# Transformer block with gated linear recurrence, biased attention and SwiGLU FFN

A Trainium2 kernel in Tile, and a series of changes to it. Each change is traced through the code, then its result is given.

The kernel runs one block over 256 tokens: 14 `w_in` column blocks feed a recurrent branch and an attention branch, sigmoid gates from eight more merge them, and an output projection and a feed-forward stage follow. `product` streams each 512-row chunk of a weight block by DMA into a `raw` tile, splits it into `hi` and `lo` on ScalarE and VectorE, and issues three matmuls per 128-row slice of the chunk and row half into two PSUM banks. Inside every product `tick()` advances generators (`hgrn_mix`, `attention`, `transpose_split` and others), so that their small steps fall between the large matmuls. Activations live in 4 KiB `t4` tiles of the pool `big`, short-lived vectors in `t2`, and small PSUM results in `bank`. Semaphores are derived from the tile accesses, and a tile whose pool is full waits for the release of an earlier tile of its tag.

## The inputs

The reference program's inputs, by name, type and shape:

~~~text
x: float32 [1, 256, 2048]
w_in: float32 [1, 2048, 11264]
b_gate: float32 [1, 4096]
norm_mix: float32 [1, 2048]
norm_ffn: float32 [1, 2048]
hgrn_lb_logits: float32 [2, 1024]
hgrn_out_gain: float32 [1, 1024]
q_gain: float32 [1, 128]
k_gain: float32 [1, 128]
rel_bias: float32 [1, 8, 191]
w_proj_a: float32 [1, 1024, 2048]
w_proj_b: float32 [1, 1024, 2048]
w_out: float32 [1, 2048, 2048]
w_ffn_in: float32 [1, 2048, 11264]
w_ffn_out: float32 [1, 5632, 2048]
~~~

## The kernel

This version passes the check below.

~~~python
from contextlib import ExitStack
import numpy as np
import concourse.bass as bass
import concourse.tile as tile
from concourse import mybir
from concourse.masks import make_identity
from concourse._compat import with_exitstack
F32 = mybir.dt.float32
F32R = mybir.dt.float32r
U32 = mybir.dt.uint32
AF = mybir.ActivationFunctionType
ALU = mybir.AluOpType
AX = mybir.AxisListType
P = 128
T = 256
D = 2048
KD = D // P
DFF = 5632
NJ = DFF // 512
EPS = 1e-6
LEVELS = (64, 32, 16, 8, 4, 2, 1)
NEG = -1e30
LN_MIN = 2.0 ** -64
C_NM, C_NF, C_LB, C_OG, C_QG, C_KG = 0, 16, 32, 48, 56, 57
NPAR = 58
PREP_AHEAD = 500
N_WARM = 5
@with_exitstack
def block_kernel(ctx: ExitStack, tc: tile.TileContext, x, x_t, w_in, w_pa, w_pb, w_out, w_fi, w_fo,
                 params, b_gate, bias, masks, out):
    nc = tc.nc
    cpool = ctx.enter_context(tc.tile_pool(name="cpool", bufs=1))
    wraw_p = ctx.enter_context(tc.tile_pool(name="wraw", bufs=5))
    whi_p = ctx.enter_context(tc.tile_pool(name="whi", bufs=4))
    wlo_p = ctx.enter_context(tc.tile_pool(name="wlo", bufs=4))
    big = ctx.enter_context(tc.tile_pool(name="big", bufs=33))
    small = ctx.enter_context(tc.tile_pool(name="small", bufs=4))
    t2_p = ctx.enter_context(tc.tile_pool(name="t2", bufs=5))
    mm = ctx.enter_context(tc.tile_pool(name="mm", bufs=4, space=bass.MemoryType.PSUM))
    aux = ctx.enter_context(tc.tile_pool(name="aux", bufs=4, space=bass.MemoryType.PSUM))
    uid = [0]
    def nm(s):
        uid[0] += 1
        return f"{s}_{uid[0]}"
    def t4(shape, s, dt=F32):
        return big.tile(shape, dt, tag="t4", name=nm(s))
    def t_small(shape, s):
        return small.tile(shape, F32, tag=s, name=nm(s))
    def t2(shape, s):
        return t2_p.tile(shape, F32, tag="t2", name=nm(s))
    def bank(shape):
        return aux.tile(shape, F32, tag="bank", name=nm("bank"))
    ident = cpool.tile([P, P], F32, tag="ident", name="ident")
    make_identity(nc, ident)
    neg_half = cpool.tile([P, 8], F32, tag="neg_half", name="neg_half")
    nc.gpsimd.memset(neg_half, -0.5)
    nc.scalar.preload_act_table(AF.Exp)
    warm = cpool.tile([P, 512], F32, tag="warm", name="warm")
    nc.vector.memset(warm, 0.0)
    warm_ps = aux.tile([P, 512], F32, tag="bank", name="warm_ps")
    for _ in range(N_WARM):
        nc.tensor.matmul(warm_ps[:, 0:256], lhsT=warm[:, 0:P], rhs=warm[:, 0:256], start=True,
                         stop=True)
    def rsqrt_mean(dst, ss, n):
        w = ss.shape[-1]
        ms = t_small([P, 8], "ms")
        nc.vector.tensor_scalar(ms[:, :w], ss, 1.0 / n, EPS, ALU.mult, ALU.add)
        nc.gpsimd.tensor_tensor(out=dst, in0=ms[:, :w], in1=neg_half[:, :w], op=ALU.pow)
    running = []
    def tick():
        for g in list(running):
            if next(g, None) is None:
                running.remove(g)
    def start(g):
        running.append(g)
    def drain():
        while running:
            tick()
    first_block = [0]
    def fetch(w, nb, kc, n=4, pinned=False):
        raw = wraw_p.tile([P, 4, 512], F32, tag="raw", name=nm("raw"))
        for k in range(0, 4, n):
            sl = slice(k, k + n)
            d = nc.sync.dma_start(out=raw[:, sl, :], in_=w[nb, kc, :, sl, :])
            if pinned:
                tc.keep_in_program_order(d)
        return raw
    def load_weights(w, nb, kc, n=2, raw=None):
        raw = fetch(w, nb, kc) if raw is None else raw
        res = []
        for hf in range(2):
            src = raw[:, 2 * hf:2 * hf + 2, :]
            hi = whi_p.tile([P, 2, 512], F32R, tag="hi", name=nm("whi"))
            lo = wlo_p.tile([P, 2, 512], F32R, tag="lo", name=nm("wlo"))
            for k in range(0, 2, n):
                sl = slice(k, k + n)
                nc.scalar.copy(hi[:, sl, :], src[:, sl, :])
                nc.vector.tensor_tensor(out=lo[:, sl, :], in0=src[:, sl, :],
                                        in1=hi[:, sl, :].bitcast(F32), op=ALU.subtract)
            res += [(hi[:, 0, :], lo[:, 0, :]), (hi[:, 1, :], lo[:, 1, :])]
        return res
    def product(w, nb, n_chunks, act, prologue=None, last=False):
        ps = [mm.tile([P, 512], F32, tag="mm", name=nm("mm")) for _ in range(2)]
        for kc in range(n_chunks):
            if prologue is not None:
                ws = load_weights(w, nb, kc, 1 if kc < 2 else 2, prologue(kc))
            else:
                with tc.high_priority(offset=min(PREP_AHEAD, tc.cur_priority - first_block[0])):
                    ws = load_weights(w, nb, kc)
            order = [(k4, m) for k4 in range(4) for m in range(2)]
            if last and kc == n_chunks - 1:
                order = [(k4, m) for m in range(2) for k4 in range(4)]
            for n, (k4, m) in enumerate(order):
                wh, wl = ws[k4]
                ah, al = act(kc * 4 + k4, m)
                nc.tensor.matmul(ps[m], lhsT=ah, rhs=wh, start=kc == 0 and k4 == 0, stop=False)
                nc.tensor.matmul(ps[m], lhsT=ah, rhs=wl, start=False, stop=False)
                nc.tensor.matmul(ps[m], lhsT=al, rhs=wh, start=False,
                                 stop=kc == n_chunks - 1 and k4 == 3)
                if n % 4 == 3:
                    tick()
        return ps
    def split_tiles(s):
        return (t4([P, 4, T], s + "h", F32R), t4([P, 4, T], s + "l", F32R))
    def transpose_pair(nat, pair):
        pt = bank([P, 2, T])
        for j in range(2):
            c = (2 * pair + j) * P
            for m in range(2):
                nc.tensor.transpose(out=pt[:, j, m * P:(m + 1) * P], in_=nat[:, m, c:c + P],
                                    identity=ident)
        return pt
    def transpose_split_pair(nat, pair, hi, lo, gain=None):
        pt = transpose_pair(nat, pair)
        if gain is None:
            sl = slice(2 * pair, 2 * pair + 2)
            nc.scalar.copy(hi[:, sl, :], pt)
            nc.vector.tensor_tensor(out=lo[:, sl, :], in0=pt, in1=hi[:, sl, :].bitcast(F32),
                                    op=ALU.subtract)
            return
        for j in range(2):
            k = 2 * pair + j
            nc.scalar.activation(hi[:, k, :], pt[:, j, :], AF.Copy, scale=gain[:, k:k + 1])
            nc.vector.scalar_tensor_tensor(out=lo[:, k, :], in0=pt[:, j, :],
                                           scalar=gain[:, k:k + 1],
                                           in1=hi[:, k, :].bitcast(F32),
                                           op0=ALU.mult, op1=ALU.subtract)
    def transpose_split(nat, hi, lo, gain=None, wait=2):
        for _ in range(wait):
            yield 1
        for pair in range(2):
            transpose_split_pair(nat, pair, hi, lo, gain)
            yield 1
    def picker(tiles):
        def act(k, m):
            hi, lo = tiles[k // 4]
            return hi[:, k % 4, m * P:(m + 1) * P], lo[:, k % 4, m * P:(m + 1) * P]
        return act
    par = cpool.tile([P, NPAR], F32, tag="par", name="par")
    xs = []
    xT = []
    ss_x = cpool.tile([P, 2, 4], F32, tag="ss_x", name="ss_x")
    r1 = cpool.tile([P, 2], F32, tag="r1", name="r1")
    def sumsq_block(src, ss, c):
        for m in range(2):
            junk = t2([P, 512], "junk")
            nc.scalar.activation(junk, src[:, m, :], AF.Square, accum_out=ss[:, m, c:c + 1])
    def rstd_rows(ss, r):
        tot = t_small([P, 8], "tot")
        nc.vector.tensor_reduce(out=tot[:, 0:2], in_=ss, axis=AX.X, op=ALU.add)
        rsqrt_mean(r, tot[:, 0:2], D)
    x_v = x.rearrange("(m p) d -> p m d", p=P)
    def x_block(c):
        xt = t4([P, 4, T], "xt")
        with tc.high_priority():
            for i in range(0, 4, 2 if c == 0 else 4):
                sl = slice(i, i + (2 if c == 0 else 4))
                tc.keep_in_program_order(
                    nc.sync.dma_start(out=xt[:, sl, :], in_=x_t[c, :, sl, :]))
                if c == 0 and i == 0:
                    tc.keep_in_program_order(nc.sync.dma_start(out=par, in_=params))
            raw = fetch(w_in, 2, c, 1 if c < 2 else 2, pinned=True)
        hi, lo = split_tiles("xT")
        xT.append((hi, lo))
        for k in range(4):
            g = par[:, C_NM + 4 * c + k:C_NM + 4 * c + k + 1]
            nc.scalar.activation(hi[:, k, :], xt[:, k, :], AF.Copy, scale=g)
            nc.vector.scalar_tensor_tensor(out=lo[:, k, :], in0=xt[:, k, :], scalar=g,
                                           in1=hi[:, k, :].bitcast(F32), op0=ALU.mult,
                                           op1=ALU.subtract)
        if c == 3:
            with tc.high_priority():
                for i in range(4):
                    xn = t4([P, 2, 512], "x")
                    tc.keep_in_program_order(
                        nc.sync.dma_start(out=xn, in_=x_v[:, :, i * 512:(i + 1) * 512]))
                    xs.append(xn)
        return raw
    act_x = picker(xT)
    ps_f0 = product(w_in, 2, 4, act_x, prologue=x_block)
    first_block[0] = tc.cur_priority
    for c in range(4):
        sumsq_block(xs[c], ss_x, c)
    rstd_rows(ss_x, r1)
    msk = cpool.tile([P, len(LEVELS), 64], F32, tag="msk", name="msk")
    tc.keep_in_program_order(nc.sync.dma_start(out=msk, in_=masks))
    seg = t4([P, 4 * T], "seg")
    nc.gpsimd.memset(seg, 1.0)
    nc.gpsimd.memset(seg.rearrange("p (n l) -> p n l", l=64)[:, :, 0:1], 0.0)
    lbm = cpool.tile([P, 8], F32, tag="lbm", name="lbm")
    lbe = cpool.tile([P, 2, 8], F32, tag="lbe", name="lbe")
    one_m = cpool.tile([P, 8], F32, tag="one_m", name="one_m")
    lb_m1 = cpool.tile([P, 8], F32, tag="lb_m1", name="lb_m1")
    lb_c = cpool.tile([P, 8], F32, tag="lb_c", name="lb_c")
    l0, l1 = par[:, C_LB:C_LB + 8], par[:, C_LB + 8:C_LB + 16]
    nc.vector.tensor_tensor(out=lbm, in0=l0, in1=l1, op=ALU.max)
    nc.vector.tensor_tensor(out=lbe[:, 0, :], in0=l0, in1=lbm, op=ALU.subtract)
    nc.vector.tensor_tensor(out=lbe[:, 1, :], in0=l1, in1=lbm, op=ALU.subtract)
    nc.scalar.activation(lbe, lbe, AF.Exp)
    nc.vector.tensor_tensor(out=lbm, in0=lbe[:, 0, :], in1=lbe[:, 1, :], op=ALU.add)
    nc.vector.reciprocal(lbm, lbm)
    nc.vector.tensor_tensor(out=lb_c, in0=lbe[:, 0, :], in1=lbm, op=ALU.mult)
    nc.vector.tensor_scalar(lb_m1, lb_c, 1.0, -1.0, ALU.mult, ALU.add)
    nc.vector.tensor_scalar(one_m, lb_c, -1.0, 1.0, ALU.mult, ALU.add)
    nc.vector.tensor_scalar(lb_c, lb_c, LN_MIN, 0.0, ALU.max, ALU.add)
    qg = cpool.tile([P, 1], F32, tag="qg", name="qg")
    nc.vector.tensor_scalar(qg, par[:, C_QG:C_QG + 1], float(P) ** -0.5, 0.0, ALU.mult, ALU.add)
    kg = par[:, C_KG:C_KG + 1]
    def silu_nat(ps, s):
        nat = t4([P, 2, 512], s)
        for m in range(2):
            sg = t2([P, 512], "sig")
            nc.scalar.activation(sg, ps[m], AF.Sigmoid, scale=r1[:, m:m + 1])
            nc.vector.scalar_tensor_tensor(out=nat[:, m, :], in0=ps[m], scalar=r1[:, m:m + 1],
                                           in1=sg, op0=ALU.mult, op1=ALU.mult)
        return nat
    def scaled_nat(ps, s):
        nat = t4([P, 2, 512], s)
        for m in range(2):
            nc.scalar.activation(nat[:, m, :], ps[m], AF.Copy, scale=r1[:, m:m + 1])
        return nat
    def hgrn_forget(ps, half, b, kk):
        snat = t4([P, 2, 512], "snat")
        for m in range(2):
            nc.scalar.activation(snat[:, m, :], ps[m], AF.Sigmoid, scale=r1[:, m:m + 1])
        yield 1
        yield 1
        lf = t4([P, 4, T], "lf")
        for pair in range(2):
            pt = transpose_pair(snat, pair)
            for j in range(2):
                h = 2 * pair + j
                g = 4 * half + h
                nc.scalar.activation(lf[:, h, :], pt[:, j, :], AF.Ln, bias=lb_c[:, g:g + 1],
                                     scale=one_m[:, g:g + 1])
                nc.vector.tensor_scalar(kk[:, h, :], pt[:, j, :], lb_m1[:, g:g + 1],
                                        one_m[:, g:g + 1], ALU.mult, ALU.add)
            yield 1
        nc.vector.tensor_tensor_scan(out=b.rearrange("p h t -> p (h t)"), data0=seg,
                                     data1=lf.rearrange("p h t -> p (h t)"), initial=0.0,
                                     op0=ALU.mult, op1=ALU.add)
    def hgrn_query(ps, qT):
        qn = silu_nat(ps, "qn")
        yield 1
        yield 1
        for pair in range(2):
            pt = transpose_pair(qn, pair)
            nc.vector.tensor_copy(qT[:, 2 * pair:2 * pair + 2, :], pt)
            yield 1
    def level_factors(L, b, kk, qT):
        n = 512 // L
        def halves(ap):
            return ap.rearrange("p h t -> p (h t)").rearrange("p (n two l) -> p n two l",
                                                              two=2, l=L)
        e = t4([P, 4, T], "lev")
        ev, bv, kv, qv = halves(e), halves(b), halves(kk), halves(qT)
        ref = bv[:, :, 0, L - 1:L].to_broadcast([P, n, L])
        nc.vector.tensor_tensor(out=ev[:, :, 0, :], in0=ref, in1=bv[:, :, 0, :], op=ALU.subtract)
        far = None
        if L == 64:
            nc.gpsimd.tensor_copy(ev[:, :, 1, :], bv[:, :, 1, :])
            far = t4([P, 4, T], "far")
            e1 = b[:, :, 127:128].to_broadcast([P, 4, 64])
            e2 = b[:, :, 191:192].to_broadcast([P, 4, 64])
            nc.vector.tensor_tensor(out=far[:, :, 0:64], in0=e[:, :, 0:64], in1=e1, op=ALU.add)
            nc.vector.tensor_tensor(out=far[:, :, 64:128], in0=e1, in1=b[:, :, 64:128],
                                    op=ALU.subtract)
            nc.gpsimd.tensor_copy(far[:, :, 128:192], b[:, :, 128:192])
            nc.vector.tensor_tensor(out=far[:, :, 192:256], in0=b[:, :, 192:256], in1=e2,
                                    op=ALU.add)
            nc.scalar.activation(far, far, AF.Exp)
            nc.vector.tensor_tensor(out=far[:, :, 0:P], in0=far[:, :, 0:P], in1=kk[:, :, 0:P],
                                    op=ALU.mult)
            nc.vector.tensor_tensor(out=far[:, :, P:T], in0=far[:, :, P:T], in1=qT[:, :, P:T],
                                    op=ALU.mult)
        else:
            nc.vector.tensor_tensor(out=ev[:, :, 1, :], in0=bv[:, :, 1, :], in1=ref,
                                    op=ALU.subtract)
        nc.scalar.activation(e, e, AF.Exp)
        nc.vector.tensor_tensor(out=ev[:, :, 0, :], in0=ev[:, :, 0, :], in1=kv[:, :, 0, :],
                                op=ALU.mult)
        nc.vector.tensor_tensor(out=ev[:, :, 1, :], in0=ev[:, :, 1, :], in1=qv[:, :, 1, :],
                                op=ALU.mult)
        return e, far
    def level_scores(li, L, e, acc):
        pl = bank([P, 8, 64])
        for h in range(4):
            for i in range(2):
                xi = e[:, h, i * P:(i + 1) * P]
                nc.tensor.matmul(pl[:, 2 * h + i, :].rearrange("p (n l) -> p n l", l=L), lhsT=xi,
                                 rhs=xi.rearrange("p (n two l) -> p n two l", two=2,
                                                  l=L)[:, :, 1, :],
                                 start=True, stop=True)
        nc.vector.copy_predicated(
            out=acc.rearrange("p g (n two l) -> p g n two l", two=2, l=L)[:, :, :, 1, :],
            mask=msk[:, li, :].bitcast(U32).rearrange("p (n l) -> p n l", l=L)[
                :, None, :, :].to_broadcast([P, 8, 64 // L, L]),
            data=pl.rearrange("p g (n l) -> p g n l", l=L))
    def hgrn_mix(half, b, kk, qT, v, sg, hi, lo):
        gain = par[:, C_OG + 4 * half:C_OG + 4 * half + 4]
        acc = t4([P, 8, P], "acc")
        e, far = level_factors(LEVELS[0], b, kk, qT)
        for pair in range(2):
            pd = bank([P, 4, P])
            for j in range(4):
                h, i = 2 * pair + j // 2, j % 2
                nc.tensor.matmul(pd[:, j, :], lhsT=kk[:, h, i * P:(i + 1) * P],
                                 rhs=qT[:, h, i * P:(i + 1) * P], start=True, stop=True)
            nc.vector.tensor_tensor(out=acc[:, 4 * pair:4 * pair + 4, :], in0=pd,
                                    in1=ident[:, None, :].to_broadcast([P, 4, P]), op=ALU.mult)
            yield 1
        yield 1
        for li, L in enumerate(LEVELS):
            if li + 1 < len(LEVELS):
                nxt, _ = level_factors(LEVELS[li + 1], b, kk, qT)
            level_scores(li, L, e, acc)
            e = nxt
            yield 1
            yield 1
        sc = t2([P, 4, P], "sc")
        pf = bank([P, 4, P])
        for h in range(4):
            nc.tensor.matmul(pf[:, h, :], lhsT=far[:, h, 0:P], rhs=far[:, h, P:T], start=True,
                             stop=True)
        nc.scalar.copy(sc, pf)
        yield 1
        y = t4([P, 2, 512], "y")
        for i in range(2):
            po = bank([P, 4, P])
            for h in range(4):
                c = slice(h * P, (h + 1) * P)
                if i == 1:
                    nc.tensor.matmul(po[:, h, :], lhsT=sc[:, h, :], rhs=v[:, 0, c], start=True,
                                     stop=False)
                nc.tensor.matmul(po[:, h, :], lhsT=acc[:, 2 * h + i, :], rhs=v[:, i, c],
                                 start=i == 0, stop=True)
            ss = t_small([P, 8], "ss")
            junk = t2([P, 512], "junk")
            for h in range(4):
                nc.scalar.activation(junk[:, h * P:(h + 1) * P], po[:, h, :], AF.Square,
                                     accum_out=ss[:, h:h + 1])
            rs = t_small([P, 8], "rs")
            rsqrt_mean(rs[:, 0:4], ss[:, 0:4], P)
            for h in range(4):
                c = slice(h * P, (h + 1) * P)
                nc.vector.scalar_tensor_tensor(out=y[:, i, c], in0=po[:, h, :],
                                               scalar=rs[:, h:h + 1], in1=sg[:, i, c],
                                               op0=ALU.mult, op1=ALU.mult)
            yield 1
        yield from transpose_split(y, hi, lo, gain, wait=2)
    def head_norm_T(ps, gain, dst, s):
        nat = scaled_nat(ps, s)
        ss = t_small([P, 8], "ss")
        for m in range(2):
            junk = t2([P, 512], "junk")
            for h in range(4):
                c = slice(h * P, (h + 1) * P)
                nc.scalar.activation(junk[:, c], nat[:, m, c], AF.Square,
                                     accum_out=ss[:, 4 * m + h:4 * m + h + 1])
        rs = t_small([P, 8], "rs")
        rsqrt_mean(rs, ss, P)
        for m in range(2):
            v = nat[:, m, :].rearrange("p (h d) -> p h d", d=P)
            nc.vector.tensor_tensor(out=v, in0=v,
                                    in1=rs[:, 4 * m:4 * m + 4, None].to_broadcast([P, 4, P]),
                                    op=ALU.mult)
        for _ in range(4):
            yield 1
        for pair in range(2):
            pt = transpose_pair(nat, pair)
            nc.scalar.activation(dst[:, 2 * pair:2 * pair + 2, :], pt, AF.Copy, scale=gain)
            yield 1
    def attention(half, pair, qT, kT, v, yh, yl):
        g = 4 * half + 2 * pair
        bt = t4([P, 2, 3 * P], "bias")
        nc.sync.dma_start(out=bt, in_=bias[g // 2])
        nc.gpsimd.memset(bt.rearrange("p h (b s) -> p h b s", b=3)[0:64, :, 1:3, 64:P], NEG)
        s = t4([P, 2, 3 * P], "s")
        for j in range(2):
            h = 2 * pair + j
            pq = bank([P, 3 * P])
            nc.tensor.matmul(pq[:, 0:T], lhsT=qT[:, h, P:T], rhs=kT[:, h, :], start=True,
                             stop=True)
            nc.tensor.matmul(pq[:, T:T + P], lhsT=qT[:, h, 0:P], rhs=kT[:, h, 0:P],
                             start=True, stop=True)
            nc.vector.tensor_tensor(out=s[:, j, :], in0=pq, in1=bt[:, j, :], op=ALU.add)
        mx = t_small([P, 8], "mx")
        sm = t_small([P, 8], "sm")
        rc = t_small([P, 8], "rc")
        nc.vector.tensor_reduce(out=mx[:, 0:2], in_=s[:, :, 0:T], axis=AX.X, op=ALU.max,
                                negate=True)
        nc.vector.tensor_reduce(out=mx[:, 2:4], in_=s[:, :, T:3 * P], axis=AX.X, op=ALU.max,
                                negate=True)
        parts = [(c, j, slice(0, T) if c < 2 else slice(T, 3 * P))
                 for c, j in ((0, 0), (1, 1), (2, 0), (3, 1))]
        for c, j, sl in parts:
            nc.scalar.activation(s[:, j, sl], s[:, j, sl], AF.Exp, bias=mx[:, c:c + 1],
                                 accum_out=sm[:, c:c + 1])
        nc.vector.reciprocal(rc[:, 0:4], sm[:, 0:4])
        for c, j, sl in parts:
            nc.vector.tensor_scalar(s[:, j, sl], s[:, j, sl], rc[:, c:c + 1], 0.0, ALU.mult,
                                    ALU.add)
        for _ in range(4):
            yield 1
        pT = t4([P, 2, 3 * P], "pT")
        for j in range(2):
            pt = bank([P, 3 * P])
            for bi in range(3):
                c = slice(bi * P, (bi + 1) * P)
                nc.tensor.transpose(out=pt[:, c], in_=s[:, j, c], identity=ident)
            nc.scalar.copy(pT[:, j, :], pt)
        yield 1
        yield 1
        po = bank([P, 2, T])
        for j in range(2):
            h = 2 * pair + j
            cv = slice(h * P, (h + 1) * P)
            nc.tensor.matmul(po[:, j, 0:P], lhsT=v[:, 0, cv], rhs=pT[:, j, T:3 * P],
                             start=True, stop=True)
            nc.tensor.matmul(po[:, j, P:T], lhsT=v[:, 0, cv], rhs=pT[:, j, 0:P], start=True,
                             stop=False)
            nc.tensor.matmul(po[:, j, P:T], lhsT=v[:, 1, cv], rhs=pT[:, j, P:T], start=False,
                             stop=True)
        sl = slice(2 * pair, 2 * pair + 2)
        nc.scalar.copy(yh[:, sl, :], po)
        nc.vector.tensor_tensor(out=yl[:, sl, :], in0=po, in1=yh[:, sl, :].bitcast(F32),
                                op=ALU.subtract)
    def after(n, g):
        for _ in range(n):
            yield 1
        yield from g
    def begin(g):
        next(g)
        start(g)
    yaT, ybT = [], []
    for half in range(2):
        ps = ps_f0 if half == 0 else product(w_in, 2 + half, 4, act_x)
        b, kk, qT = (t4([P, 4, T], s) for s in ("b", "kk", "qT"))
        begin(hgrn_forget(ps, half, b, kk))
        begin(hgrn_query(product(w_in, 0 + half, 4, act_x), qT))
        v = scaled_nat(product(w_in, 4 + half, 4, act_x), "v")
        sg = silu_nat(product(w_in, 6 + half, 4, act_x), "sg")
        yaT.append(split_tiles("ya"))
        start(hgrn_mix(half, b, kk, qT, v, sg, *yaT[half]))
    for half in range(2):
        qT, kT = (t4([P, 4, T], s) for s in ("qbT", "kbT"))
        begin(head_norm_T(product(w_in, 8 + half, 4, act_x), qg, qT, "qb"))
        begin(head_norm_T(product(w_in, 10 + half, 4, act_x), kg, kT, "kb"))
        v = scaled_nat(product(w_in, 12 + half, 4, act_x), "vb")
        ybT.append(split_tiles("yb"))
        start(after(1, attention(half, 0, qT, kT, v, *ybT[half])))
        start(after(4, attention(half, 1, qT, kT, v, *ybT[half])))
    gates = {}
    for nb in range(4):
        for br in range(2):
            c = 4 * br + nb
            bg = t2([P, 512], "bg")
            nc.sync.dma_start(out=bg, in_=b_gate[c:c + 1, :].to_broadcast([P, 512]))
            ps = product(w_in, 14 + c, 4, act_x)
            gt = t4([P, 2, 512], "gate")
            for m in range(2):
                nc.vector.scalar_tensor_tensor(out=gt[:, m, :], in0=ps[m], scalar=r1[:, m:m + 1],
                                               in1=bg, op0=ALU.mult, op1=ALU.add)
                nc.scalar.activation(gt[:, m, :], gt[:, m, :], AF.Sigmoid)
            gates[br, nb] = gt
    act_a, act_b = picker(yaT), picker(ybT)
    mT = []
    for nb in range(4):
        ga, gb = gates[0, nb], gates[1, nb]
        ps = product(w_pa, nb, 2, act_a)
        for m in range(2):
            nc.vector.tensor_tensor(out=ga[:, m, :], in0=ps[m], in1=ga[:, m, :], op=ALU.mult)
        ps = product(w_pb, nb, 2, act_b)
        for m in range(2):
            nc.vector.tensor_tensor(out=gb[:, m, :], in0=ps[m], in1=gb[:, m, :], op=ALU.mult)
            nc.gpsimd.tensor_tensor(out=gb[:, m, :], in0=ga[:, m, :], in1=gb[:, m, :], op=ALU.add)
        mT.append(split_tiles("mT"))
        start(transpose_split(gb, *mT[nb]))
    act_m = picker(mT)
    x2T = []
    ss2 = cpool.tile([P, 2, 4], F32, tag="ss2", name="ss2")
    r2 = cpool.tile([P, 2], F32, tag="r2", name="r2")
    for nb in range(4):
        ps = product(w_out, nb, 4, act_m)
        for m in range(2):
            nc.vector.tensor_tensor(out=xs[nb][:, m, :], in0=ps[m], in1=xs[nb][:, m, :],
                                    op=ALU.add)
        x2T.append(split_tiles("x2T"))
        start(transpose_split(xs[nb], *x2T[nb], gain=par[:, C_NF + 4 * nb:C_NF + 4 * nb + 4]))
        sumsq_block(xs[nb], ss2, nb)
    rstd_rows(ss2, r2)
    act_x2 = picker(x2T)
    hT = []
    for j in range(NJ):
        ps = product(w_fi, j, 4, act_x2)
        hn = t4([P, 2, 512], "hn")
        for m in range(2):
            nc.scalar.activation(hn[:, m, :], ps[m], AF.Silu, scale=r2[:, m:m + 1])
        ps = product(w_fi, NJ + j, 4, act_x2)
        for m in range(2):
            nc.vector.scalar_tensor_tensor(out=hn[:, m, :], in0=ps[m], scalar=r2[:, m:m + 1],
                                           in1=hn[:, m, :], op0=ALU.mult, op1=ALU.mult)
        hT.append(split_tiles("hT"))
        start(transpose_split(hn, *hT[j]))
    act_h = picker(hT)
    out_v = out.rearrange("(m p) d -> p m d", p=P)
    for nb in range(4):
        ps = product(w_fo, nb, NJ, act_h, last=nb == 3)
        for m in range(2):
            pieces = 2 if nb == 3 and m == 1 else 1
            w = 512 // pieces
            for i in range(pieces):
                sl = slice(i * w, (i + 1) * w)
                nc.vector.tensor_tensor(out=xs[nb][:, m, sl], in0=ps[m][:, sl],
                                        in1=xs[nb][:, m, sl], op=ALU.add)
                nc.sync.dma_start(out=out_v[:, m, nb * 512 + i * w:nb * 512 + (i + 1) * w],
                                  in_=xs[nb][:, m, sl])
def _blocks(w):
    k, n = w.shape
    return np.ascontiguousarray(
        w.reshape(k // 512, 4, P, n // 512, 512).transpose(3, 0, 2, 1, 4))
def _level_masks():
    m = np.zeros((P, len(LEVELS), 64), np.float32)
    s = np.arange(P)[:, None]
    j = np.arange(64)[None, :]
    for i, L in enumerate(LEVELS):
        m[:, i, :] = (s // (2 * L) == j // L) & (s % (2 * L) < L)
    return m
def kernel(**inputs):
    import concourse.bacc as bacc
    from concourse.bass_utils import run_bass_kernel_spmd
    a = {k: np.asarray(v) for k, v in inputs.items()}
    cols = lambda v: v.reshape(-1, P).T
    params = np.concatenate(
        [cols(a["norm_mix"][0]), cols(a["norm_ffn"][0]), cols(a["hgrn_lb_logits"][0]),
         cols(a["hgrn_lb_logits"][1]), cols(a["hgrn_out_gain"][0]), cols(a["q_gain"][0]),
         cols(a["k_gain"][0])], axis=1)
    tq, ts = np.arange(P)[:, None], np.arange(P)[None, :]
    own = np.clip(tq - ts, -63, 127) + 63
    before = np.clip(tq - ts + P, -63, 127) + 63
    idx = np.concatenate([before, own, own], axis=1)
    bias = a["rel_bias"][0][:, idx].reshape(4, 2, P, 3 * P).transpose(0, 2, 1, 3)
    arrays = {
        "x": a["x"][0],
        "x_t": a["x"][0].T.reshape(4, 4, P, T).transpose(0, 2, 1, 3),
        "w_in": _blocks(a["w_in"][0]), "w_pa": _blocks(a["w_proj_a"][0]),
        "w_pb": _blocks(a["w_proj_b"][0]), "w_out": _blocks(a["w_out"][0]),
        "w_fi": _blocks(a["w_ffn_in"][0]), "w_fo": _blocks(a["w_ffn_out"][0]),
        "params": params, "b_gate": a["b_gate"][0].reshape(8, 512), "bias": bias,
        "masks": _level_masks(),
    }
    arrays = {f"in_{k}": np.ascontiguousarray(v) for k, v in arrays.items()}
    nc = bacc.Bacc("TRN2", target_bir_lowering=False, num_devices=1,
                   dynamic_dma_scratch_size=1024)
    args = []
    for k, v in arrays.items():
        ap = nc.dram_tensor(k, v.shape, mybir.dt.from_np(v.dtype), kind="ExternalInput").ap()
        if k.startswith("in_w_"):
            ap = ap.rearrange("n c p k f -> n c p k f")
        args.append(ap)
    args.append(nc.dram_tensor("out", (T, D), F32, kind="ExternalOutput").ap())
    with tile.TileContext(nc, schedule_with_timeline_sim=True) as tc:
        block_kernel(tc, *args)
    r = run_bass_kernel_spmd(nc, [arrays], core_ids=[0])
    return r.results[0]["out"].reshape(1, T, D)
~~~

## The check

Each version is built for the chip and then run in the instruction-level simulator with its race detector on. The run must end, and the outputs must be finite and agree with the reference within bounds. A version can fail by a data race (a PSUM bank conflict among them), a semaphore race, a deadlock, NaN or inf, wrong values, a read of memory that it has not written, or a refusal by the build. The simulator fills memory that was never written with NaN and refuses most reads of bytes that still belong to an earlier tile. Tile gives a tile its slot at its first write; tiles of one tag take their slots in the order in which the code first writes them, while other ready work may be reordered; a deadlock over slots is found when the kernel is built.

## Change 1, to the kernel above

~~~diff
--- before.py
+++ after.py
@@ -35,7 +35,8 @@
     wlo_p = ctx.enter_context(tc.tile_pool(name="wlo", bufs=4))
     big = ctx.enter_context(tc.tile_pool(name="big", bufs=33))
     small = ctx.enter_context(tc.tile_pool(name="small", bufs=4))
-    t2_p = ctx.enter_context(tc.tile_pool(name="t2", bufs=5))
+    t6_p = ctx.enter_context(tc.tile_pool(name="t6", bufs=2))
+    t2_p = ctx.enter_context(tc.tile_pool(name="t2", bufs=3))
     mm = ctx.enter_context(tc.tile_pool(name="mm", bufs=4, space=bass.MemoryType.PSUM))
     aux = ctx.enter_context(tc.tile_pool(name="aux", bufs=4, space=bass.MemoryType.PSUM))
     uid = [0]
~~~

The change cuts the `t2` pool from five buffers to three and opens a second pool, `t6`, with two buffers from which no tile is drawn. Two things are to be checked: whether a pool that never hands out a tile is accepted by the build, and whether three slots cover the `junk`, `sig`, `sc` and `bg` tiles that must be live together, in their order of first write.

A pool's slots belong to its tags, each sized to the largest tile of that tag. `t6` has no tag, so its two buffers reserve no bytes and nothing waits on them. A `t2` tile is 512 floats, 2 KiB per partition, so `t2` falls from 10 KiB to 6 KiB and the pools still fit.

All four kinds share `tag="t2"`. A `junk` tile is only written, by `AF.Square`; a `sig` tile is read by the `scalar_tensor_tensor` right after it. `sc` is written in step 18 of `hgrn_mix` (2 + 1 + 14 yields come first) and read in step 20 by `lhsT=sc[:, h, :]`. A four-chunk product ticks eight times, so steps 17 to 24 fall inside one product, block 5 or block 12 of `w_in`, and only the `junk` of `i == 0` is first written in between.

`bg` spans a product, but 48 ticks lie between the start of the second `hgrn_mix` and the first `bg`, and that generator ends within 25. At each first write at most one earlier tile has readers still ahead, so three slots always free one.

Verdict: it passes the check.

Result: the version passed the check.

## Change 2, to the kernel above

~~~diff
--- before.py
+++ after.py
@@ -30,10 +30,10 @@
                  params, b_gate, bias, masks, out):
     nc = tc.nc
     cpool = ctx.enter_context(tc.tile_pool(name="cpool", bufs=1))
-    wraw_p = ctx.enter_context(tc.tile_pool(name="wraw", bufs=5))
-    whi_p = ctx.enter_context(tc.tile_pool(name="whi", bufs=4))
-    wlo_p = ctx.enter_context(tc.tile_pool(name="wlo", bufs=4))
-    big = ctx.enter_context(tc.tile_pool(name="big", bufs=33))
+    wraw_p = ctx.enter_context(tc.tile_pool(name="wraw", bufs=3))
+    whi_p = ctx.enter_context(tc.tile_pool(name="whi", bufs=3))
+    wlo_p = ctx.enter_context(tc.tile_pool(name="wlo", bufs=3))
+    big = ctx.enter_context(tc.tile_pool(name="big", bufs=39))
     small = ctx.enter_context(tc.tile_pool(name="small", bufs=4))
     t2_p = ctx.enter_context(tc.tile_pool(name="t2", bufs=5))
     mm = ctx.enter_context(tc.tile_pool(name="mm", bufs=4, space=bass.MemoryType.PSUM))
@@ -54,7 +54,6 @@
     make_identity(nc, ident)
     neg_half = cpool.tile([P, 8], F32, tag="neg_half", name="neg_half")
     nc.gpsimd.memset(neg_half, -0.5)
-    nc.scalar.preload_act_table(AF.Exp)
     warm = cpool.tile([P, 512], F32, tag="warm", name="warm")
     nc.vector.memset(warm, 0.0)
     warm_ps = aux.tile([P, 512], F32, tag="bank", name="warm_ps")
@@ -77,21 +76,20 @@
         while running:
             tick()
     first_block = [0]
-    def fetch(w, nb, kc, n=4, pinned=False):
+    def fetch(w, nb, kc, fine):
         raw = wraw_p.tile([P, 4, 512], F32, tag="raw", name=nm("raw"))
-        for k in range(0, 4, n):
-            sl = slice(k, k + n)
-            d = nc.sync.dma_start(out=raw[:, sl, :], in_=w[nb, kc, :, sl, :])
-            if pinned:
-                tc.keep_in_program_order(d)
+        for k in range(0, 4, 1 if fine else 4):
+            sl = slice(k, k + (1 if fine else 4))
+            nc.sync.dma_start(out=raw[:, sl, :], in_=w[nb, kc, :, sl, :])
         return raw
-    def load_weights(w, nb, kc, n=2, raw=None):
-        raw = fetch(w, nb, kc) if raw is None else raw
+    def load_weights(w, nb, kc, fine, raw=None):
+        raw = fetch(w, nb, kc, fine) if raw is None else raw
         res = []
         for hf in range(2):
             src = raw[:, 2 * hf:2 * hf + 2, :]
             hi = whi_p.tile([P, 2, 512], F32R, tag="hi", name=nm("whi"))
             lo = wlo_p.tile([P, 2, 512], F32R, tag="lo", name=nm("wlo"))
+            n = 1 if fine else 2
             for k in range(0, 2, n):
                 sl = slice(k, k + n)
                 nc.scalar.copy(hi[:, sl, :], src[:, sl, :])
@@ -103,10 +101,10 @@
         ps = [mm.tile([P, 512], F32, tag="mm", name=nm("mm")) for _ in range(2)]
         for kc in range(n_chunks):
             if prologue is not None:
-                ws = load_weights(w, nb, kc, 1 if kc < 2 else 2, prologue(kc))
+                ws = load_weights(w, nb, kc, kc == 0, prologue(kc))
             else:
                 with tc.high_priority(offset=min(PREP_AHEAD, tc.cur_priority - first_block[0])):
-                    ws = load_weights(w, nb, kc)
+                    ws = load_weights(w, nb, kc, False)
             order = [(k4, m) for k4 in range(4) for m in range(2)]
             if last and kc == n_chunks - 1:
                 order = [(k4, m) for m in range(2) for k4 in range(4)]
@@ -170,32 +168,31 @@
         nc.vector.tensor_reduce(out=tot[:, 0:2], in_=ss, axis=AX.X, op=ALU.add)
         rsqrt_mean(r, tot[:, 0:2], D)
     x_v = x.rearrange("(m p) d -> p m d", p=P)
-    def x_block(c):
-        xt = t4([P, 4, T], "xt")
-        with tc.high_priority():
+    raws, xraw = [], []
+    with tc.high_priority():
+        for c in range(4):
+            xt = t4([P, 4, T], "xt")
             for i in range(0, 4, 2 if c == 0 else 4):
                 sl = slice(i, i + (2 if c == 0 else 4))
-                tc.keep_in_program_order(
-                    nc.sync.dma_start(out=xt[:, sl, :], in_=x_t[c, :, sl, :]))
+                nc.sync.dma_start(out=xt[:, sl, :], in_=x_t[c, :, sl, :])
                 if c == 0 and i == 0:
-                    tc.keep_in_program_order(nc.sync.dma_start(out=par, in_=params))
-            raw = fetch(w_in, 2, c, 1 if c < 2 else 2, pinned=True)
+                    nc.sync.dma_start(out=par, in_=params)
+            xraw.append(xt)
+            raws.append(fetch(w_in, 2, c, c == 0))
+        for c in range(4):
+            xt = t4([P, 2, 512], "x")
+            nc.sync.dma_start(out=xt, in_=x_v[:, :, c * 512:(c + 1) * 512])
+            xs.append(xt)
+    def x_block(c):
         hi, lo = split_tiles("xT")
         xT.append((hi, lo))
         for k in range(4):
             g = par[:, C_NM + 4 * c + k:C_NM + 4 * c + k + 1]
-            nc.scalar.activation(hi[:, k, :], xt[:, k, :], AF.Copy, scale=g)
-            nc.vector.scalar_tensor_tensor(out=lo[:, k, :], in0=xt[:, k, :], scalar=g,
+            nc.scalar.activation(hi[:, k, :], xraw[c][:, k, :], AF.Copy, scale=g)
+            nc.vector.scalar_tensor_tensor(out=lo[:, k, :], in0=xraw[c][:, k, :], scalar=g,
                                            in1=hi[:, k, :].bitcast(F32), op0=ALU.mult,
                                            op1=ALU.subtract)
-        if c == 3:
-            with tc.high_priority():
-                for i in range(4):
-                    xn = t4([P, 2, 512], "x")
-                    tc.keep_in_program_order(
-                        nc.sync.dma_start(out=xn, in_=x_v[:, :, i * 512:(i + 1) * 512]))
-                    xs.append(xn)
-        return raw
+        return raws[c]
     act_x = picker(xT)
     ps_f0 = product(w_in, 2, 4, act_x, prologue=x_block)
     first_block[0] = tc.cur_priority
@@ -203,7 +200,7 @@
         sumsq_block(xs[c], ss_x, c)
     rstd_rows(ss_x, r1)
     msk = cpool.tile([P, len(LEVELS), 64], F32, tag="msk", name="msk")
-    tc.keep_in_program_order(nc.sync.dma_start(out=msk, in_=masks))
+    nc.sync.dma_start(out=msk, in_=masks)
     seg = t4([P, 4 * T], "seg")
     nc.gpsimd.memset(seg, 1.0)
     nc.gpsimd.memset(seg.rearrange("p (n l) -> p n l", l=64)[:, :, 0:1], 0.0)
~~~

The change resizes the weight pools to three buffers and `big` to 39, hoists the first loads of `x_t`, `w_in` and `x` ahead of `x_block`, and drops `preload_act_table` and the program-order pins. Two things are to be checked: whether the fourth hoisted `raw` fetch can get one of three slots without blocking what frees it, and whether the enlarged `big` fits in SBUF and covers its live tiles.

The hoisted loop fetches `raws[0]` to `raws[3]` before any split. Three loads take the three `raw` slots; the fourth waits for the readers of `raws[0]`, the `nc.scalar.copy` and `ALU.subtract` pairs of `load_weights` at `kc == 0`. Those need `raws[0]` and two of the three `hi` and `lo` slots, and no `t4` tile. The `xT` tiles follow the four `x` tiles in `t4` order, but the unpinned `x` loads have free slots and may pass the waiting fetch. The fourth fetch therefore blocks nothing that frees its slot. In later chunks a `raw` tile waits for the splits of the tile three before it, and a `hi` or `lo` tile waits for matmuls of one of the two chunks before it, so these waits run only backwards.

The weight pools and `big` took 40 + 16 + 16 + 132 = 204 KiB; they now take 24 + 12 + 12 + 156 = 204 KiB, so they fit. The opening holds 4 `xt`, 4 `x` and 8 `xT` tiles. The recurrence holds 4 `xs`, 8 `xT`, `seg`, up to 12 tiles of one `hgrn_mix` and 8 of the next half: 33. At `j` = 10 the feed-forward holds 4 `xs`, 8 `x2T`, 20 `hT` and one `hn`: 33. Both lie under 39.

Verdict: it passes the check.

Result: the version passed the check.

## Change 3, on top of change 2

~~~diff
--- before.py
+++ after.py
@@ -33,7 +33,7 @@
     wraw_p = ctx.enter_context(tc.tile_pool(name="wraw", bufs=3))
     whi_p = ctx.enter_context(tc.tile_pool(name="whi", bufs=3))
     wlo_p = ctx.enter_context(tc.tile_pool(name="wlo", bufs=3))
-    big = ctx.enter_context(tc.tile_pool(name="big", bufs=39))
+    big = ctx.enter_context(tc.tile_pool(name="big", bufs=37))
     small = ctx.enter_context(tc.tile_pool(name="small", bufs=4))
     t2_p = ctx.enter_context(tc.tile_pool(name="t2", bufs=5))
     mm = ctx.enter_context(tc.tile_pool(name="mm", bufs=4, space=bass.MemoryType.PSUM))
@@ -184,7 +184,7 @@
             nc.sync.dma_start(out=xt, in_=x_v[:, :, c * 512:(c + 1) * 512])
             xs.append(xt)
     def x_block(c):
-        hi, lo = split_tiles("xT")
+        hi, lo = (cpool.tile([P,4,T],F32R,tag=f"xt{c}{z}",name=nm("xT")) for z in range(2)) if c==0 else split_tiles("xT")
         xT.append((hi, lo))
         for k in range(4):
             g = par[:, C_NM + 4 * c + k:C_NM + 4 * c + k + 1]
~~~

The change places the first chunk's `hi` and `lo` tiles of `xT` in `cpool` under their own tags and reduces `big` from 39 buffers to 37. Two things are to be checked: whether the two `cpool` tiles get separate storage that holds until the last product reading `act_x`, and whether 37 `t4` slots cover every later stage, the `hT` stage included, without a circular wait.

For `c==0` the generator expression draws two tiles from `cpool` with `tag=f"xt{c}{z}"`, so the tags are `xt00` and `xt01`. Each tag is drawn once in a pool with `bufs=1`, so each has its own 4 KiB slot and no later tile of the tag ever claims it. `xT.append((hi, lo))` puts them at index 0, where `picker` finds them for `k` 0 to 3 until the last gate product. Their storage holds.

They add 8 KiB to `cpool`, while `big` falls from 156 KiB to 148 KiB, so the total stays that of the version it starts from. The recurrence now holds 4 `xs`, 6 `xT`, `seg`, up to 12 tiles of one `hgrn_mix` and 8 of the next half: 31.

In the feed-forward stage, `hn` at `j` = 10 finds 4 `xs`, 8 `x2T` and 20 `hT` tiles live: 33 with itself. The last `hT` pair is first written in the ticks of `product(w_fo, 0, ...)`, after the last `w_fi` product has read the eight `x2T` tiles. No first write needs a slot held by its own successor, and 37 slots suffice.

Verdict: it passes the check.

Result: the version passed the check.

## Change 4, to the kernel above

~~~diff
--- before.py
+++ after.py
@@ -30,7 +30,7 @@
                  params, b_gate, bias, masks, out):
     nc = tc.nc
     cpool = ctx.enter_context(tc.tile_pool(name="cpool", bufs=1))
-    wraw_p = ctx.enter_context(tc.tile_pool(name="wraw", bufs=5))
+    wraw_p = ctx.enter_context(tc.tile_pool(name="wraw", bufs=4))
     whi_p = ctx.enter_context(tc.tile_pool(name="whi", bufs=4))
     wlo_p = ctx.enter_context(tc.tile_pool(name="wlo", bufs=4))
     big = ctx.enter_context(tc.tile_pool(name="big", bufs=33))
~~~

The change lowers the `wraw` pool from five buffers to four and leaves everything else as it was. Two things are to be checked: whether the pinned opening DMAs in `x_block` can all issue in program order with four `raw` slots, and whether each later `raw` fetch waits only on `hi` and `lo` splits that can finish without it.

`x_block` runs for `c` = 0 to 3 and calls `fetch(..., pinned=True)` once each, so the opening writes exactly four `raw` tiles: four slots, no wait. Between them stand the pinned `xt` loads. In `t4` order `xt` of chunk 1 follows the `hi` and `lo` of chunk 0, whose first writes need no load but `xt` of chunk 0 and `par`, both earlier in the pinned order. The opening's 4 `xt`, 8 `xT` and 4 `x` tiles fit in 33 slots. Each pinned load thus depends only on loads ahead of it.

From the fifth on, raw tile n + 4 waits for the splits of raw tile n, the `nc.scalar.copy` and `ALU.subtract` lines. These write two `hi` and two `lo` tiles out of four slots each, so they wait for the matmuls of chunk n - 2. Those matmuls read the `hi` and `lo` of chunk n - 2 and activations made by earlier code; none reads raw tile n + 4. The wait runs only backwards through the chunks, so it always ends.

Verdict: it passes the check.

Result: the version passed the check.

## Change 5, on top of change 2

~~~diff
--- before.py
+++ after.py
@@ -33,7 +33,7 @@
     wraw_p = ctx.enter_context(tc.tile_pool(name="wraw", bufs=3))
     whi_p = ctx.enter_context(tc.tile_pool(name="whi", bufs=3))
     wlo_p = ctx.enter_context(tc.tile_pool(name="wlo", bufs=3))
-    big = ctx.enter_context(tc.tile_pool(name="big", bufs=39))
+    big = ctx.enter_context(tc.tile_pool(name="big", bufs=37))
     small = ctx.enter_context(tc.tile_pool(name="small", bufs=4))
     t2_p = ctx.enter_context(tc.tile_pool(name="t2", bufs=5))
     mm = ctx.enter_context(tc.tile_pool(name="mm", bufs=4, space=bass.MemoryType.PSUM))
@@ -188,8 +188,8 @@
         xT.append((hi, lo))
         for k in range(4):
             g = par[:, C_NM + 4 * c + k:C_NM + 4 * c + k + 1]
-            nc.scalar.activation(hi[:, k, :], xraw[c][:, k, :], AF.Copy, scale=g)
-            nc.vector.scalar_tensor_tensor(out=lo[:, k, :], in0=xraw[c][:, k, :], scalar=g,
+            nc.scalar.activation(hi[:, k, :], xraw[c][:, k, :], AF.Copy, scale=1.0)
+            nc.vector.scalar_tensor_tensor(out=lo[:, k, :], in0=xraw[c][:, k, :], scalar=1.0,
                                            in1=hi[:, k, :].bitcast(F32), op0=ALU.mult,
                                            op1=ALU.subtract)
         return raws[c]
~~~

The change reduces `big` from 39 buffers to 37 and replaces the per-partition scale `g` with 1.0 in both instructions of `x_block` that split `xraw` into `hi` and `lo`. Two things are to be checked: whether 37 slots cover the `t4` tiles live at once in every stage, and whether the `norm_mix` gain still enters every `w_in` product that the reference scales by it.

A `t4` tile is 4 KiB, so 37 slots take 148 KiB, 8 KiB less than in the version it starts from. The recurrence holds 4 `xs`, 8 `xT`, `seg`, up to 12 tiles of one `hgrn_mix` and 8 of the next half: 33. The feed-forward at `j` = 10 holds 4 `xs`, 8 `x2T`, 20 `hT` and one `hn`: also 33. The slots cover every stage.

`params` carries `norm_mix` in columns 0 to 15, and `g` slices one of them per 128 rows. The Trainium skill's page "ScalarE: Activation LUTs" gives an activation as `func(scale * in + bias)`. With `scale=1.0`, `hi` is the rounded bare x, and with `scalar=1.0`, `lo` is x minus `hi`; `g` is computed and unused. The weights come from `_blocks(a["w_in"][0])`, a reshape and transpose, and `r1` comes from sums of squares of `xs`.

So term k of the contraction in every `w_in` product lacks its factor `norm_mix[k]`. The recurrence, the attention and all eight gate blocks read these products through `act_x`, and the wrong values run through `w_out` into `out`.

Verdict: it gives wrong values.

Result: the version gave wrong values.

~~~text
output 0 (1, 256, 2048): relative error 7.201e-01 (under 2e-2 is asked for); farthest at (0, 88, 1472): 77.35555267333984 for -595.9420166015625
~~~
